# A change to a kernel

A Trainium2 kernel in Tile. Each change is traced through the code before it is run; then its result is given, and at the end why.

## The inputs

From the reference program:

~~~python
D_MODEL = 1024
BATCH = 1
SEQ = 1024
DEPTH = 2
DEC_BATCH = 8
DEC_SEQ = 4
PAST_LEN = 2048
PAGE_SIZE = 128
HEAD_DIM = 64
N_Q_HEADS = 8
N_KV_HEADS = 2
Q_PER_KV = N_Q_HEADS // N_KV_HEADS
ATTN_WIDTH = N_Q_HEADS * HEAD_DIM
KV_WIDTH = N_KV_HEADS * HEAD_DIM
WINDOW = 128
ROPE_THETA = 10000.0
ATTN_SCALE = HEAD_DIM ** -0.5
SSM_HEAD_DIM = 64
N_SSM_HEADS = 16
SSM_WIDTH = N_SSM_HEADS * SSM_HEAD_DIM
N_SSM_GROUPS = 2
HEADS_PER_GROUP = N_SSM_HEADS // N_SSM_GROUPS
D_STATE = 128
CONV_W = 4
CONV_DIM = SSM_WIDTH + 2 * N_SSM_GROUPS * D_STATE
SSD_CHUNK = 128
MIX_WIDTH = ATTN_WIDTH + SSM_WIDTH
SPLITS = [ATTN_WIDTH,
          ATTN_WIDTH + KV_WIDTH,
          ATTN_WIDTH + 2 * KV_WIDTH,
          ATTN_WIDTH + 2 * KV_WIDTH + SSM_WIDTH,
          ATTN_WIDTH + 2 * KV_WIDTH + SSM_WIDTH + CONV_DIM]
IN_PROJ_WIDTH = ATTN_WIDTH + 2 * KV_WIDTH + SSM_WIDTH + CONV_DIM + N_SSM_HEADS
D_FF = -(-8 * D_MODEL // (3 * 256)) * 256
EPS = 1e-6
def setup_inputs(seed: int = 0) -> dict:
    key = jax.random.key(seed)
    ks = jax.random.split(key, 24)
    f32 = jnp.float32
    def nrm(k, shape, scale):
        return jax.random.normal(k, shape, f32) * scale
    n_win = min(WINDOW, PAST_LEN)
    dt0 = jnp.exp(jax.random.uniform(ks[10], (DEPTH, N_SSM_HEADS), f32)
                  * (math.log(0.1) - math.log(0.001)) + math.log(0.001))
    return {
        'x_prompt': nrm(ks[0], (BATCH, SEQ, D_MODEL), 1.0),
        'x_sample': nrm(ks[1], (DEC_BATCH, DEC_SEQ, D_MODEL), 1.0),
        'cache_win_k': nrm(ks[2], (DEPTH, DEC_BATCH, n_win, N_KV_HEADS, HEAD_DIM), 1.0),
        'cache_win_v': nrm(ks[3], (DEPTH, DEC_BATCH, n_win, N_KV_HEADS, HEAD_DIM), 1.0),
        'state_conv': nrm(ks[4], (DEPTH, DEC_BATCH, CONV_W - 1, CONV_DIM), 1.0),
        'state_ssm': nrm(ks[5], (DEPTH, DEC_BATCH, N_SSM_HEADS, SSM_HEAD_DIM, D_STATE), 0.5),
        'norm_mix': 1.0 + nrm(ks[6], (DEPTH, D_MODEL), 0.02),
        'w_in': nrm(ks[7], (DEPTH, D_MODEL, IN_PROJ_WIDTH), D_MODEL ** -0.5),
        'q_norm': 1.0 + nrm(ks[8], (DEPTH, HEAD_DIM), 0.02),
        'k_norm': 1.0 + nrm(ks[9], (DEPTH, HEAD_DIM), 0.02),
        'sinks': nrm(ks[11], (DEPTH, N_Q_HEADS), 0.5),
        'conv_w': nrm(ks[12], (DEPTH, CONV_W, CONV_DIM), CONV_W ** -0.5),
        'conv_b': nrm(ks[13], (DEPTH, CONV_DIM), 0.01),
        'dt_bias': dt0 + jnp.log(-jnp.expm1(-dt0)),
        'a_log': jnp.log(jax.random.uniform(ks[14], (DEPTH, N_SSM_HEADS), f32, 1.0, 16.0)),
        'd_skip': 1.0 + nrm(ks[15], (DEPTH, N_SSM_HEADS), 0.1),
        'ssm_norm': 1.0 + nrm(ks[16], (DEPTH, SSM_WIDTH), 0.02),
        'w_out': nrm(ks[17], (DEPTH, MIX_WIDTH, D_MODEL), MIX_WIDTH ** -0.5),
        'norm_ffn': 1.0 + nrm(ks[18], (DEPTH, D_MODEL), 0.02),
        'w_gate_up': nrm(ks[19], (DEPTH, D_MODEL, 2 * D_FF), D_MODEL ** -0.5),
        'w_down': nrm(ks[20], (DEPTH, D_FF, D_MODEL), D_FF ** -0.5),
    }
def setup_inputs(seed=0):
    import zlib
    import numpy as np
    out = dict(_drawn_inputs(seed))
    spreads = {}
    factors = {'q_norm': 21.354, 'sinks': 42.914, 'conv_b': 2.899, 'ssm_norm': 2.88, 'norm_ffn': 3.295}
    for name, (base, spread) in spreads.items():
        noise = np.random.default_rng([zlib.crc32(name.encode()), seed]).standard_normal(out[name].shape)
        drawn = base * np.exp(spread * noise) if base else spread * noise
        out[name] = __import__('jax').numpy.asarray(drawn.astype(out[name].dtype))
    for name, factor in factors.items():
        out[name] = (out[name] * factor).astype(out[name].dtype)
    return out
~~~

## The kernel

This version passes the check below. Parts that the changes do not touch are left out, as marked.

~~~python
from collections import deque
from contextlib import ExitStack
import numpy as np
import concourse.bass as bass
import concourse.tile as tile
from concourse import mybir
from concourse._compat import with_exitstack
F32 = mybir.dt.float32
F32R = mybir.dt.float32r
I32 = mybir.dt.int32
AF = mybir.ActivationFunctionType
ALU = mybir.AluOpType
AX = mybir.AxisListType
P = 128
L = 2
D = 1024
S = 1024
NB = 8
NS = 32
T = S + NS
TW = 352
NT = 3
KD = 8
FF = 2816
EPS = 1e-6
THETA = 10000.0
PAST = 2048
NEG = -1e30
FBLOCKS = (5, 5, 4, 4, 4)
IN_ORDER = "d x10 x8 x0 x1 x2 z0 x3 z1 x11 z2 x9 x4 z3 x5 z4 x6 z5 x7 z6 v z7 k q0 q1 q2 q3".split()
LATE = [(0, 1), (1, 1), (2, 1), (3, 1), (4, 2), (6, 2)]
AHEAD = 1
WB = 5
BACC = dict(dynamic_dma_scratch_size=1024)
Q0, K0, V0, Z0, X0, DT0 = 0, 512, 640, 768, 1792, 3328
def _shape_constants():
# ... lines 37 to 61 left out
    pos = np.concatenate([np.arange(S), np.tile(PAST + np.arange(4), NB)]).astype(np.float32)
# ... lines 63 to 67 left out
CONST, COFF, COSSIN = _shape_constants()
class Flow:
    def __init__(self, tc):
        self.tc, self.anchor = tc, None
        self.queue, self.slow, self.soon, self.open = deque(), deque(), [], set()
    def push(self, name, gen, after=0):
        self.open.add(name)
        if after:
            self.soon.append([after, lambda: self.queue.append((name, gen))])
        else:
            self.queue.append((name, gen))
    def later(self, f, after=1):
        self.soon.append([after, f])
    def push_slow(self, name, gen):
        self.open.add(name)
        self.slow.append((name, gen))
    def step(self, queue=None):
        queue = self.queue if queue is None else queue
        while queue:
            name, gen = queue[0]
            try:
                next(gen)
                return
            except StopIteration:
                queue.popleft()
                self.open.discard(name)
# ... lines 94 to 108 left out
    def need(self, *names):
        while any(n in self.open for n in names):
            self.tick()
    def drain(self):
        while self.queue or self.soon or self.slow:
            self.tick()
def tsl(t):
    return slice(t * TW, (t + 1) * TW)
def psl(t):
    return slice(t * TW, min((t + 1) * TW, S))
@with_exitstack
def body(ctx: ExitStack, tc, A, outs):
    nc = tc.nc
    (y_p, y_s, o_wkp, o_wvp, o_convp, o_ssmp, o_wks, o_wvs, o_convs, o_ssms) = outs
    V, SC, G, TE, SY = nc.vector, nc.scalar, nc.gpsimd, nc.tensor, nc.sync
    sb = ctx.enter_context(tc.tile_pool(name="sb", bufs=1))
    ps = ctx.enter_context(tc.tile_pool(name="ps", bufs=1, space=bass.MemoryType.PSUM))
    dr = ctx.enter_context(tc.tile_pool(name="dr", bufs=1, space=bass.MemoryType.DRAM))
    count = [0]
    def mk(tag, shape, dtype=F32, bufs=1):
        count[0] += 1
        return sb.tile(shape, dtype, tag=tag, name=f"{tag}_{count[0]}", bufs=bufs)
    def slot(tag, shape, dtype=F32):
        return mk(tag, shape, dtype, 2 if tag[0] == "F" else 1)
    def bank(tag, bufs):
        count[0] += 1
        return ps.tile([P, 512], F32, tag=tag, name=f"{tag}_{count[0]}", bufs=bufs)
    def gbank():
        return bank("g", 3)
    def pbank():
        return bank("p", 5)
    def bigs():
        return [mk("big", [P, T], bufs=8) for _ in range(8)]
    cst = sb.tile([P, CONST.shape[1]], F32, name="cst")
# ... lines 143 to 145 left out
    def C(n):
        o, w = COFF[n]
        return cst[:, o:o + w]
# ... lines 149 to 151 left out
    def load_x(b):
        r = slot(("A0", "A1", "A2", "A3", "A4", "A5", "F3", "F3", "F2")[b], [P, D])
        if b < 8:
            SY.dma_start(out=r, in_=A["x_prompt"][0, b * P:(b + 1) * P, :])
        else:
            SY.dma_start(out=r[0:NS], in_=A["x_sample"].rearrange("b t d -> (b t) d"))
        xr.append(r)
    for b in range(3):
        load_x(b)
    vc = sb.tile([P, 176], F32, name="vc")
# ... lines 162 to 164 left out
    def col(i):
        return vc[:, i:i + 1]
    def g_mix(l, k): return col(l * 8 + k)
    def g_ffn(l, k): return col(16 + l * 8 + k)
    def g_ssm(l, k): return col(32 + l * 8 + k)
    def c_b(l, m): return col(48 + l * 12 + m)
    def g_q(l): return col(72 + l)
    def g_k(l): return col(74 + l)
    def c_w(l, w, m): return col(80 + (l * 4 + w) * 12 + m)
    flow = Flow(tc)
    flip = [0]
    def split(hi, lo, src, eng=None):
        SC.copy(hi, src)
        if eng is None:
            flip[0] += 1
            eng = V if flip[0] % 2 else G
        eng.tensor_tensor(lo, src, hi.bitcast(F32), op=ALU.subtract)
    wlist, wready, load = deque(), {}, [None]
    def load_next():
        k, (fill, nk, cw) = wlist.popleft()
        raw = mk("w", [P, nk, cw], bufs=WB)
        load[0] = fill(raw)
        hi = mk("whi", [P, nk, cw], F32R, bufs=3)
        lo = mk("w", [P, nk, cw], F32R, bufs=WB)
        SC.copy(hi, raw)
        G.tensor_tensor(lo, raw, hi.bitcast(F32), op=ALU.subtract)
        wready[k] = hi, lo
    def weights(key):
        while wlist and (key not in wready or len(wready) <= AHEAD):
            load_next()
        return wready.pop(key)
    def w_cols(w, l, r0, nk, c0, cw):
        src = w[l, r0:r0 + nk * P, c0:c0 + cw].rearrange("(k p) m -> p k m", p=P)
        return lambda raw: SY.dma_start(out=raw, in_=src)
    def mm3(out, w, c0, cw, xs, nk, start=True, stop=True):
        hi, lo = w
        c = slice(c0, c0 + cw)
        for k in range(nk):
            xh, xl = xs(k)
            TE.matmul(out, lhsT=hi[:, k, c], rhs=xh, start=(start and k == 0), stop=False)
            TE.matmul(out, lhsT=hi[:, k, c], rhs=xl, start=False, stop=False)
            TE.matmul(out, lhsT=lo[:, k, c], rhs=xh, start=False, stop=(stop and k == nk - 1))
    def act_tiles():
        return ([mk("ahi", [P, KD, TW], F32R, 3) for _ in range(NT)],
                [mk("alo", [P, KD, TW], F32R, 3) for _ in range(NT)])
    def rsqrt(tag, src, n, bufs=2, scale=1.0):
# ... lines 211 to 222 left out
    def rstd_of(sq, n):
        w = sq.shape[-1]
        q = w // 4
        pt = pbank()
        for c in range(4):
            TE.matmul(pt[0:q, 16 * c:16 * c + 1], lhsT=sq[:, c * q:(c + 1) * q], rhs=ones[:, 0:1], start=True, stop=True)
        return rsqrt("r4", pt[0:q, 0:64:16], n)
    def on_all(y):
        q = y.shape[0]
        pt = pbank()
        for c in range(4):
            TE.transpose(pt[:, c * q:(c + 1) * q], y[:, c:c + 1].to_broadcast([q, P]), ident[0:q, 0:q])
        return pt[:, 0:4 * q]
    def rstd_heads(sq):
        q = TW // 4
        pt = pbank()
        for c in range(4):
            TE.matmul(pt[0:q, 2 * c:2 * c + 2], lhsT=sq[:, c * q:(c + 1) * q], rhs=blk[:, 0:P:64], start=True, stop=True)
        return rsqrt("r8", pt[0:q, 0:8], 64)
    def on_heads(y):
        q = TW // 4
        pt = pbank()
        for a in range(2):
            ye = mk("R", [q, 4, 64], bufs=3)
            V.tensor_copy(ye, y[:, 4 * a:4 * a + 4].unsqueeze(2).to_broadcast([q, 4, 64]))
            for c in range(2):
                TE.transpose(pt[:, (2 * a + c) * q:(2 * a + c + 1) * q], ye[:, 2 * c:2 * c + 2, :].rearrange("p h d -> p (h d)"), ident[0:q, 0:q])
        return pt[:, 0:TW]
    def norm_sq(k, src, acc):
        if k == 0:
            SC.activation(acc, src, AF.Square)
        else:
            sq = mk("nsq", [P, TW], bufs=2)
            SC.activation(sq, src, AF.Square)
            V.tensor_tensor(acc, acc, sq, op=ALU.add)
    def norm_end(x, gcol, u, t, acc):
        r = on_all(rstd_of(acc, D))
        for k in range(KD):
            s = mk("nu", [P, TW], bufs=3)
            V.scalar_tensor_tensor(s, x[k][:, tsl(t)], gcol(k), r, op0=ALU.mult, op1=ALU.mult)
            split(u[0][t][:, k, :], u[1][t][:, k, :], s, G if k % 4 else V)
    def accs():
        return [mk("R", [P, 380], bufs=3)[:, 0:TW] for _ in range(NT)]
    def halves(u):
        return lambda t: lambda k: (u[0][t][:, k, :], u[1][t][:, k, :])
    def rows(pairs):
        return lambda t: lambda k: (pairs[k][0][:, tsl(t)], pairs[k][1][:, tsl(t)])
    def accumulate(x, name, nk, xs, norm=None, after=None):
        def one(m, t, w, c0):
            pt = gbank()
            mm3(pt[:, 0:TW], w, c0, P, xs(t), nk)
            d = x[m][:, tsl(t)]
            flow.anchor = V.tensor_tensor(d, pt[:, 0:TW], d, op=ALU.add)
            if norm:
                norm_sq(m, d, norm[2][t])
            flow.tick()
# ... lines 279 to 295 left out
    def spill(x, dst):
        for k in range(KD):
            SY.dma_start(out=dst[k * P:(k + 1) * P, :], in_=x[k])
    xd = [dr.tile([D, T], F32, name=f"xd{l}") for l in range(L)]
    acd = [dr.tile([16, S], F32, name=f"acd{l}") for l in range(L)]
    cbd = [dr.tile([2, 2, NS, P], F32, name=f"cbd{l}") for l in range(L)]
    for l in range(L):
        def win_cols(c0, cw=P, l=l):
            return w_cols(A["w_in"], l, 0, KD, c0, cw), KD, cw
        def q_cols(i, l=l):
            win = A["w_in"][l].rearrange("(k p) m -> p k m", p=P)
            def fill(raw):
                for g in range(2):
                    c0 = Q0 + g * 256 + i * 64
                    d = SY.dma_start(out=raw[:, :, g * 64:g * 64 + 64], in_=win[:, :, c0:c0 + 64])
                return d
            return fill, KD, P
        def attn_rows(m, n, l=l):
            def fill(raw):
                for g in range(2):
                    d = SY.dma_start(out=raw[64 * g:64 * g + 64],
                                 in_=A["w_out"][l, g * 256:g * 256 + 256, m * P:(m + n) * P].rearrange("(i p) m -> p i m", p=64))
                return d
            return fill, 4, n * P
# ... lines 320 to 344 left out
    s9 = sb.tile([P, 9], F32, name="s9")
    V.memset(s9, 0.0)
    rb = slot("F2", [P, T])
    for t in range(NT):
# ... lines 349 to 354 left out
        def rows_to_columns(src):
            pt = pbank()
            for i, m in enumerate(n):
                TE.transpose(pt[:, i * P:i * P + m], src(i)[0:m], ident[0:m, 0:m])
            return pt[:, 0:w]
# ... lines 360 to 364 left out
        for k in range(KD):
            s = mk("nu", [P, TW], bufs=3)
            V.scalar_tensor_tensor(s, x[k][:, tsl(t)], g_mix(0, k), rb[:, tsl(t)], op0=ALU.mult, op1=ALU.mult)
            split(u[0][t][:, k, :], u[1][t][:, k, :], s, V if k % 4 == 3 else G)
# ... lines 369 to 383 left out
    h16 = sb.tile([16, 8], F32, name="h16")
# ... lines 385 to 389 left out
    bc16 = sb.tile([P, 48], F32, name="bc16")
# ... lines 391 to 396 left out
    def sel(j):
        t = mk("sel", [16, 2, 64], bufs=2)
        G.tensor_copy(t, ident[0:16, 2 * j:2 * j + 2].unsqueeze(2).to_broadcast([16, 2, 64]))
        return t.rearrange("p h d -> p (h d)")
    dcol = sb.tile([P, 8, 2], F32, name="dcol")
    skc = sb.tile([P, 2, 2], F32, name="skc")
# ... lines 403 to 407 left out
    for j in range(8):
        TE.matmul(pt[:, 2 * j:2 * j + 2], lhsT=sel(j), rhs=h16[0:16, 4:6], start=True, stop=True)
    for g in range(2):
        TE.matmul(pt[:, 16 + 2 * g:18 + 2 * g], lhsT=selk[:, g].rearrange("p a i t -> p (a i t)"), rhs=h16[0:8, 6:8], start=True, stop=True)
    V.tensor_copy(dcol, pt[:, 0:16].rearrange("p (j l) -> p j l", j=8))
    V.tensor_scalar(skc, pt[:, 16:20].rearrange("p (j l) -> p j l", j=2), -1.0, None, op0=ALU.mult)
    spill(x, xd[0])
    for l in range(L):
        def proj(*parts):
            ws = [weights((l, p[0])) for p in parts]
            for t in range(NT):
                for w, p in zip(ws, parts):
                    pt = gbank()
                    mm3(pt[0:p[1], 0:TW], w, 0, p[1], halves(u)(t), KD)
                    p[2](t, pt)
                    flow.tick()
        dtT = slot("A4", [16, T])
        W = P + NS
        dt, acum, wdec, endx = mk("dt", [P, W]), mk("acum", [P, P]), mk("wdec", [P, P]), mk("endx", [P, P])
        sr = mk("sr", [16, 96 + P])
        def steps():
# ... lines 429 to 452 left out
            pt = pbank()
            TE.matmul(pt[:, 0:P], lhsT=tri, rhs=dtA, start=True, stop=True)
            TE.matmul(pt[:, P:2 * P], lhsT=ones, rhs=dtA, start=True, stop=True)
            V.tensor_copy(acum, pt[:, 0:P])
            V.tensor_tensor(wdec, pt[:, P:2 * P], acum, op=ALU.subtract)
            SC.activation(wdec, wdec, AF.Exp)
            V.tensor_tensor(wdec, wdec, dt[:, 0:P], op=ALU.mult)
# ... lines 460 to 471 left out
            V.tensor_copy(sr[:, 0:32], dts)
            V.tensor_tensor(sr[:, 32:64].rearrange("p (b t) -> p b t", t=4), sac[:, :, 3:4].to_broadcast([16, NB, 4]), sac, op=ALU.subtract)
            SC.activation(sr[:, 32:64], sr[:, 32:64], AF.Exp)
            V.tensor_tensor(sr[:, 32:64], sr[:, 32:64], dts, op=ALU.mult)
            SC.activation(sr[:, 64:96], sac.rearrange("p b t -> p (b t)"), AF.Exp)
            s4 = sr[:, 96:96 + P].rearrange("p (b q s) -> p b q s", b=NB, q=4)
            for q in range(4):
                V.tensor_tensor(s4[:, :, q, :], sac[:, :, q:q + 1].to_broadcast([16, NB, 4]), sac, op=ALU.subtract)
            V.tensor_scalar(sr[:, 96:], sr[:, 96:], 0.0, None, op0=ALU.min)
            SC.activation(sr[:, 96:], sr[:, 96:], AF.Exp)
# ... lines 482 to 492 left out
        def conv(m, dst):
            prev = [None]
            def evac(t, pt):
                n = min(TW, S - t * TW)
                R = mk("R", [P, 380], bufs=3)
# ... lines 498 to 517 left out
        def smalls(tag):
            return mk(tag, [P, 8, NS])
        xs3 = mk("xs3", [P, 3, 8, NS])
        xss, xdts, eacs = (xs3[:, i] for i in range(3))
        yin, yit, zs = (smalls(n) for n in ("yin", "yit", "zs"))
        xdds = mk("xdds", [P, 8, NS], bufs=2)
# ... lines 524 to 526 left out
        def prep(g, ct, bt):
# ... lines 528 to 531 left out
            for h in range(2):
                pt = pbank()
                p2 = pbank()
                for c in range(4):
                    sl = slice((h * 4 + c) * P, (h * 4 + c + 1) * P)
                    TE.transpose(pt[:, c * P:(c + 1) * P], bt[:, sl], ident)
                    TE.matmul(p2[:, c * P:(c + 1) * P], lhsT=bt[:, sl], rhs=ct[:, sl], start=True, stop=True)
                SC.copy(bk[:, h * 4:h * 4 + 4, :], pt.rearrange("p (c n) -> p c n", c=4))
                V.tensor_tensor(cm[:, h * 4:h * 4 + 4, :], p2.rearrange("p (c n) -> p c n", c=4),
                                tri.unsqueeze(1).to_broadcast([P, 4, P]), op=ALU.mult)
                yield
            pr = mk("nu", [P, NB, 4, 4], bufs=3)
            for b in range(NB):
                bs = slice(S + b * 4, S + b * 4 + 4)
# ... lines 546 to 548 left out
            for i, s in enumerate((bt, ct)):
                TE.transpose(pt[0:NS, i * P:(i + 1) * P], s[:, S:T], ident)
            tok = mk("nu", [NS, 2, P], bufs=3)
            V.tensor_copy(tok.rearrange("p a n -> p (a n)"), pt[0:NS, 0:2 * P])
            for i in range(2):
                SY.dma_start(out=cbd[l][i, g], in_=tok[:, i, :])
            pt = pbank()
            TE.matmul(pt[:, 0:P], lhsT=ones, rhs=pr.rearrange("p b q s -> p (b q s)"), start=True, stop=True)
            V.tensor_copy(cbs, pt[:, 0:P])
            yield
        def ssd(j):
            g, y = j // 4, ys[j]
            ct, bk, cm, cbs = groups[g]
            H = slot("A4", [P, 8, P])
            bcs, tts, xds, pys = {}, {}, {}, {}
            for hf in range(2):
# ... lines 565 to 576 left out
                for hh in range(2):
                    for c in range(4):
                        cc = (2 * j + hh) * 8 + hf * 4 + c
                        V.tensor_scalar(tt[:, hh, c * P:(c + 1) * P], bc[:, hh, c * P:(c + 1) * P],
                                        acum[:, cc:cc + 1], 0.0, op0=ALU.subtract, op1=ALU.min)
                SC.activation(tt, tt, AF.Exp)
                SC.activation(bc, bc, AF.Exp)
# ... lines 584 to 586 left out
            for hf in range(2):
                tt, xd2 = tts[hf], xds[hf]
                pS = pbank()
                for c in range(4):
                    TE.matmul(pS[:, c * P:(c + 1) * P], lhsT=bk[:, hf * 4 + c, :],
                              rhs=xd2[:, 1, c].rearrange("p h d -> p (h d)"), start=True, stop=True)
                for c in range(4):
                    ci = hf * 4 + c
# ... lines 595 to 603 left out
                for c in range(4):
                    q = slice(c * P, (c + 1) * P)
                    for hh in range(2):
                        TE.matmul(py[hh * 64:hh * 64 + 64, q], lhsT=xd2[:, 0, c, hh, :], rhs=tt[:, hh, q],
                                  start=(c == 0), stop=False)
                yield
            for hf in range(2):
                sl = slice(hf * 512, hf * 512 + 512)
                py, bc = pys[hf], bcs[hf]
                for c in range(4):
                    ci = hf * 4 + c
                    q = slice(c * P, (c + 1) * P)
                    for hh in range(2):
                        if ci:
                            TE.matmul(py[hh * 64:hh * 64 + 64, q], lhsT=H[:, ci - 1, hh * 64:hh * 64 + 64], rhs=bc[:, hh, q],
                                      start=False, stop=(c == 3))
                V.scalar_tensor_tensor(y[:, sl], y[:, sl], dcol[:, j, l:l + 1], py, op0=ALU.mult, op1=ALU.add)
                if hf == 0:
# ... lines 622 to 628 left out
        def ssd_samples(j):
# ... lines 630 to 633 left out
            pt = pbank()
            TE.matmul(pt[:, 0:96 + P], lhsT=se, rhs=sr, start=True, stop=True)
            V.tensor_tensor(xdts[:, j, :], xss[:, j, :], pt[:, 0:32], op=ALU.mult)
            V.tensor_tensor(xdds[:, j, :], xss[:, j, :], pt[:, 32:64], op=ALU.mult)
# ... lines 638 to 643 left out
        def both(j):
            s = ssd_samples(j)
            for i, _ in enumerate(ssd(j)):
                if i < 2:
                    next(s, None)
                yield
        def hpn(states, g, b):
            return states[l, b, 8 * g:8 * g + 8].rearrange("(j h) p n -> (h p) j n", h=2)
        def stream(g):
            for b in range(NB):
                for i in range(2):
                    sc = mk("sc", [P, 8, P])
                    SY.dma_start(out=sc[:, 0:2], in_=hpn(A["state_ssm"], g, b)[:, 2 * i:2 * i + 2])
                    SY.dma_start(out=sc[:, 2:6], in_=cbd[l][1, g, b * 4:b * 4 + 4].partition_broadcast(P))
                    yield
                    for jj in range(2):
                        j = 4 * g + 2 * i + jj
                        for t in range(4):
                            V.tensor_tensor_reduce(mk("mb", [P, P]), sc[:, jj], sc[:, 2 + t], 1.0, 0.0, ALU.mult, ALU.add, yiv[:, j, b, t:t + 1])
                        yield
        gaccs = {}
        def zgate(j):
            if j % 4 == 0:
                gaccs[j // 4] = slot("A3", [P, T])
            y, gacc = ys[j], gaccs[j // 4]
            def evac(t, pt):
                n = min(TW, S - t * TW)
                sz = mk("nu", [P, TW], bufs=3)
                SC.activation(sz[:, 0:n], pt[:, 0:n], AF.Silu)
                if n < TW:
                    SC.activation(zs[:, j, :], pt[:, n:TW], AF.Silu)
                ysl, ga = y[:, psl(t)], gacc[:, psl(t)]
                flow.anchor = V.tensor_tensor(ysl, ysl, sz[:, 0:n], op=ALU.mult)
                if j % 4 == 0:
                    SC.activation(ga, ysl, AF.Square)
                else:
                    SC.activation(sz[:, 0:n], ysl, AF.Square)
                    G.tensor_tensor(ga, ga, sz[:, 0:n], op=ALU.add)
            return f"z{j}", P, evac
        def gnorm(g):
            for t in range(NT):
                y = rstd_of(gaccs[g][:, psl(t)], 512)
                yield
                yield
                r = on_all(y)
                for j in range(4 * g, 4 * g + 4):
                    V.scalar_tensor_tensor(ys[j][:, psl(t)], ys[j][:, psl(t)], g_ssm(l, j), r, op0=ALU.mult, op1=ALU.mult)
                yield
        def xs(j):
            ys.append(mk("big", [P, T], bufs=8))
            proj(conv(j, ys[j]))
            flow.push(f"ssd{j}", both(j))
        def z(j):
            flow.need(f"ssd{j}")
            proj(zgate(j))
        ct = slot("A0", [P, T])
        bt = mk("big", [P, T], bufs=8)
        proj(("d", 16, lambda t, pt: V.tensor_scalar(dtT[:, tsl(t)], pt[0:16, 0:TW], h16[:, l:l + 1], None, op0=ALU.add)),
             conv(10, ct))
        flow.push("steps", steps())
        proj(conv(8, bt))
        flow.push("prep0", prep(0, ct, bt))
        xs(0)
        xs(1)
        flow.push_slow("str0", stream(0))
        with tc.issue_after(load[0].ins):
            SY.dma_start(out=o_wks[l, :, 0:124], in_=A["cache_win_k"][l, :, 4:128])
            SY.dma_start(out=o_wvs[l, :, 0:124], in_=A["cache_win_v"][l, :, 4:128])
        xs(2)
        z(0)
        xs(3)
        z(1)
        ct = slot("A5", [P, T])
        bt = mk("big", [P, T], bufs=8)
        proj(conv(11, ct))
        z(2)
        proj(conv(9, bt))
        flow.need("ssd3")
        flow.push("prep1", prep(1, ct, bt))
        xs(4)
        z(3)
        flow.push("gn0", gnorm(0))
        flow.push_slow("str1", stream(1))
        xs(5)
        z(4)
        xs(6)
        z(5)
        xs(7)
        z(6)
        vT = slot("A0", [P, T])
        proj(("v", P, lambda t, pt: SC.copy(vT[:, tsl(t)], pt[:, 0:TW])))
        z(7)
        flow.push("gn1", gnorm(1))
        vtok = slot("A1", [P, 8, P])
        vsm = mk("vsm", [NS, P])
        def vtoks():
            for h in range(2):
                pt = pbank()
                for c in range(4):
                    TE.transpose(pt[:, c * P:(c + 1) * P], vT[:, (h * 4 + c) * P:(h * 4 + c + 1) * P], ident)
                SC.copy(vtok[:, h * 4:h * 4 + 4, :], pt.rearrange("p (c n) -> p c n", c=4))
            pt = pbank()
            TE.transpose(pt[0:NS, 0:P], vT[:, S:T], ident)
            V.tensor_copy(vsm, pt[0:NS, 0:P])
        vtoks()
        cos = slot("F1", [P, T])
        sin = slot("F1", [P, T])
        SY.dma_start(out=cos, in_=A["cs"][0])
        SY.dma_start(out=sin, in_=A["cs"][1])
        rq = mk("rq", [P, 4, 8, 2])
        def rope(d, t):
            rot = mk("nu", [P, TW], bufs=3)
            for b in range(4):
                s = b ^ 1
                SC.copy(rot[b * 32:b * 32 + 32], d[s * 32:s * 32 + 32])
            V.tensor_tensor(d, d, cos[:, tsl(t)], op=ALU.mult)
            G.tensor_tensor(rot, rot, sin[:, tsl(t)], op=ALU.mult)
            V.tensor_tensor(d, d, rot, op=ALU.add)
        def kproj(t, pt):
            sq = mk("nsq", [P, TW], bufs=2)
            d = kT[:, tsl(t)]
            SC.activation(sq, pt[:, 0:TW], AF.Square)
            SC.copy(d, pt[:, 0:TW])
            def rest():
                y = rstd_heads(sq)
                def end():
                    V.scalar_tensor_tensor(d, d, g_k(l), on_heads(y), op0=ALU.mult, op1=ALU.mult)
                    rope(d, t)
                flow.later(end, 1)
            flow.later(rest, 0)
        def qproj(i):
            pq = []
            def evac(t, pt):
                sq = mk("nsq", [P, TW], bufs=2)
                d = qT[i][:, tsl(t)]
                SC.activation(sq, pt[:, 0:TW], AF.Square)
                SC.activation(d, pt[:, 0:TW], AF.Copy, scale=g_q(l))
                def rest():
                    if t == 0:
                        pq.append(pbank())
                    p = pq[0]
                    a, end = t * TW, min((t + 1) * TW, S)
                    while a < end:
                        n, r0 = a // P, a % P
                        m = min(end, (n + 1) * P) - a
                        TE.matmul(p[r0:r0 + m, 2 * n:2 * n + 2], lhsT=sq[:, a - t * TW:a - t * TW + m], rhs=blk[:, 0:P:64], start=True, stop=True)
                        a += m
                    if t == 2:
                        V.tensor_copy(rq[:, i].rearrange("p n g -> p (n g)"), rsqrt("rq", p[:, 0:16], 64, 1, -0.125))
                        pt = pbank()
                        TE.matmul(pt[:, 0:NS], lhsT=blk, rhs=sq[:, S - 2 * TW:TW], start=True, stop=True)
                        ds = qT[i][:, S:T]
                        V.tensor_tensor(ds, ds, rsqrt("rs", pt[:, 0:NS], 64, 1), op=ALU.mult)
                    rope(d, t)
                flow.later(rest)
            return f"q{i}", P, evac
        def sample_y():
            V.tensor_tensor(yin, yin, eacs, op=ALU.mult)
            V.tensor_tensor(yin, yin, yit, op=ALU.add)
            for j in range(8):
                V.scalar_tensor_tensor(yin[:, j, :], xss[:, j, :], dcol[:, j, l:l + 1], yin[:, j, :], op0=ALU.mult, op1=ALU.add)
            V.tensor_tensor(yin, yin, zs, op=ALU.mult)
            V.tensor_tensor(yit, yin, yin, op=ALU.mult)
            gs = mk("gs", [P, 2, NS])
            for g in range(2):
                V.tensor_reduce(gs[:, g, :], yit[:, 4 * g:4 * g + 4, :].rearrange("p j t -> p t j"), axis=AX.X, op=ALU.add)
            yield
            pt = pbank()
            TE.matmul(pt[:, 0:2 * NS], lhsT=ones, rhs=gs.rearrange("p g t -> p (g t)"), start=True, stop=True)
            r = rsqrt("rg", pt[:, 0:2 * NS], 512, 1)
            for j in range(8):
                V.scalar_tensor_tensor(ys[j][:, S:T], yin[:, j, :], g_ssm(l, j), r[:, (j // 4) * NS:(j // 4 + 1) * NS], op0=ALU.mult, op1=ALU.mult)
            yield
        def conv_states():
            for i in range(3):
                pt = pbank()
                for m in range(4):
                    TE.transpose(pt[0:27, m * P:(m + 1) * P], rc[:, i * 4 + m, :], ident)
                ro = slot("F2", [27, 512])
                V.tensor_copy(ro, pt[0:27, :])
                SY.dma_start(out=o_convp[l, 0, :, i * 512:(i + 1) * 512], in_=ro[0:3])
                SY.dma_start(out=o_convs[l, :, :, i * 512:(i + 1) * 512].rearrange("b t c -> (b t) c"), in_=ro[3:27])
                yield
        kT = slot("A0", [P, T])
        proj(("k", P, kproj))
        flow.push("cs", conv_states())
        qT = [slot(tag, [P, T]) for tag in ("A2", "A4", "A5", "A3")]
        proj(qproj(0))
        flow.need("str0", "str1")
        flow.push("sy", sample_y())
        proj(qproj(1))
        flow.need("gn1", "sy")
        mix = act_tiles()
        q3 = qproj(3)
        def mixed(t, pt):
            q3[2](t, pt)
            for j in range(8):
                split(mix[0][t][:, j, :], mix[1][t][:, j, :], ys[j][:, tsl(t)])
        proj(qproj(2), ("q3", P, mixed))
        mask = C("mask")
        smask = C("smask").rearrange("p (b k) -> p b k", b=2)
        sinkb = bc16[:, 32 + l * 8:40 + l * 8]
        def score(s, ps, keep, scale, sink, m):
            V.tensor_tensor_reduce(s, ps, keep, scale, sink, ALU.add, ALU.min, m)
        def softmax(s, m, sc):
            n, w = s.shape[1:3]
            den = mk("sd", [P, 4], bufs=2)
            for i in range(n):
                SC.activation(s[:, i], s[:, i], AF.Exp, bias=m[:, i:i + 1], scale=-1.0, accum_out=den[:, i:i + 1])
            V.reciprocal(den, den)
            for i in range(n):
                sc.tensor_scalar(s[:, i, 0:w - 1], s[:, i, 0:w - 1], den[:, i:i + 1], None, op0=ALU.mult)
        S_, PT_ = {}, {}
        kring = mk("xs3", [P, 3, 2, P], F32R)
        def places(n):
            return ((n - n % 2, n - 1 + n % 2) if n else (0,))
        def halves_of(n):
            b = slice(n * P, (n + 1) * P)
            qs2 = mk("sc", [P, 8, P], F32R) if n else None
            for g in range(2):
                r, o = slice(64 * g, 64 * g + 64), slice(64 - 64 * g, 128 - 64 * g)
                for i in range(4 if n else 0):
                    SC.copy(qs2[r, 4 * g + i, :], qT[i][r, b])
                    G.tensor_tensor(qs2[o, 4 * g + i, :], qT[i][r, b], qs2[r, 4 * g + i, :].bitcast(F32), op=ALU.subtract)
                SC.copy(kring[r, g, n % 2, :], kT[r, b])
                G.tensor_copy(kring[o, g, n % 2, :], kT[r, b])
                G.tensor_tensor(kring[r, 2, n % 2, :], kT[r, b], kring[r, g, n % 2, :].bitcast(F32), op=ALU.subtract)
            return qs2
        def scores(n, qs2):
            w = 256 if n else P
            for g in range(2):
                r = slice(64 * g, 64 * g + 64)
                s = S_[n, g] = slot(("F1", "F2")[g], [P, 4, 257])
                m = mk("sm", [P, 4], bufs=2)
                G.tensor_copy(s[:, :, w], sinkb[:, 4 * g:4 * g + 4])
                for i2 in range(2):
                    pt = pbank()
                    for i in range(2):
                        h = 2 * i2 + i
                        out = pt[:, i * 256:i * 256 + w]
                        if n:
                            TE.matmul(out, lhsT=qs2[:, 4 * g + h, :], rhs=kring[:, g].rearrange("p a k -> p (a k)"), start=True, stop=False)
                            TE.matmul(out, lhsT=qs2[r, 4 * g + h, :], rhs=kring[r, 2].rearrange("p a k -> p (a k)"), start=False, stop=True)
                        else:
                            TE.matmul(out, lhsT=qT[h][r, 0:P], rhs=kT[r, 0:P], start=True, stop=True)
                        c0 = P * (n % 2)
                        score(s[:, h, 0:w], out, mask[:, c0:c0 + w], rq[:, h, n, g:g + 1],
                              sinkb[:, 4 * g + h:4 * g + h + 1], m[:, h:h + 1])
                softmax(s[:, :, 0:w + 1], m, V)
        def transp(n):
            for g in range(2):
                s = S_.pop((n, g))
                pT = PT_[n, g] = slot("F3", [P, 2, 4, P])
                for h in range(len(places(n))):
                    pt = pbank()
                    for i in range(4):
                        TE.transpose(pt[:, i * P:(i + 1) * P], s[:, i, h * P:(h + 1) * P], ident)
                    (V.tensor_copy if g else SC.copy)(pT[:, h], pt.rearrange("p (i q) -> p i q", i=4))
        def pv(n):
            po = pbank()
            blocks = places(n)
            for h, kb in enumerate(blocks):
                for g in range(2):
                    TE.matmul(po[64 * g:64 * g + 64, :], lhsT=vtok[:, kb, 64 * g:64 * g + 64],
                              rhs=PT_[n, g][:, h].rearrange("p i q -> p (i q)"), start=(h == 0), stop=(h == len(blocks) - 1))
            for i in range(4):
                (V.tensor_copy if i % 2 else SC.copy)(qT[i][:, n * P:(n + 1) * P], po[:, i * P:(i + 1) * P])
        def attention():
            scores(0, halves_of(0))
            qs2 = halves_of(1)
            yield
            for n in range(8):
                if n < 7:
                    scores(n + 1, qs2)
                    yield
                transp(n)
                if n < 6:
                    qs2 = halves_of(n + 2)
                yield
                pv(n)
                yield
        def sample_attention():
            kc = slot("F2", [P, NB, P])
            SY.dma_start(out=kc, in_=A["cache_win_k"][l].rearrange("b k g d -> k b (g d)"))
            yield
            yield
            kcT = slot("F3", [P, NB, P])
            for h in range(2):
                pt = pbank()
                for c in range(4):
                    TE.transpose(pt[:, c * P:(c + 1) * P], kc[:, h * 4 + c, :], ident)
                SC.copy(kcT[:, h * 4:h * 4 + 4, :], pt.rearrange("p (c k) -> p c k", c=4))
            vcc = slot("F3", [P, NB, P])
            SY.dma_start(out=vcc, in_=A["cache_win_v"][l].rearrange("b k g d -> k b (g d)"))
            qs = mk("qs", [P, NB, 2, 4, 4])
            V.memset(qs, 0.0)
            for i in range(4):
                V.tensor_copy(qs[:, :, 0, i, :], qT[i][:, S:T].rearrange("p (b t) -> p b t", t=4))
            yield
            ss = slot("F2", [P, 4, 161])
            G.tensor_copy(ss[:, :, 160].rearrange("p (g b) -> p g b", g=2), skc[:, :, l:l + 1].to_broadcast([P, 2, 2]))
            m = mk("sm", [P, 4], bufs=2)
            for g in range(2):
                r = slice(64 * g, 64 * g + 64)
                pt = pbank()
                for bh in range(2):
                    for bb in range(4):
                        b = bh * 4 + bb
                        lq = qs[r, b].rearrange("p a i t -> p (a i t)")
                        for c0, rhs in ((0, kcT[r, b, :]), (P, kT[r, S:T])):
                            c0 += bh * 160
                            TE.matmul(pt[32 * bb:32 * bb + 32, c0:c0 + rhs.shape[-1]], lhsT=lq, rhs=rhs, start=True, stop=True,
                                      tile_position=(64 * g, 32 * bb))
                for bh in range(2):
                    a = 2 * g + bh
                    score(ss[:, a, 0:160], pt[:, bh * 160:bh * 160 + 160], smask[:, bh], -0.125, skc[:, g, l:l + 1], m[:, a:a + 1])
            softmax(ss, m, V)
            yield
            for n, c0 in ((P, S - P), (NS, S)):
                pt = pbank()
                TE.transpose(pt[0:n, 0:P], kT[:, c0:c0 + n], ident)
                wk = mk("ho", [P, P])
                V.tensor_copy(wk[0:n], pt[0:n, 0:P])
                if n == P:
                    SY.dma_start(out=o_wkp[l, 0].rearrange("k g d -> k (g d)"), in_=wk)
                    SY.dma_start(out=o_wvp[l, 0].rearrange("k g d -> k (g d)"), in_=vtok[:, 7, :])
                else:
                    for b in range(NB):
                        SY.dma_start(out=o_wks[l, b, 124:128].rearrange("k g d -> k (g d)"), in_=wk[b * 4:b * 4 + 4])
                        SY.dma_start(out=o_wvs[l, b, 124:128].rearrange("k g d -> k (g d)"), in_=vsm[b * 4:b * 4 + 4])
            yield
            p1, p2 = pbank(), pbank()
            for a in range(4):
                TE.transpose(p1[:, a * P:(a + 1) * P], ss[:, a, 0:P], ident)
                TE.transpose(p2[0:NS, a * P:(a + 1) * P], ss[:, a, P:160], ident)
            pcn = slot("F1", [P, 2, 4, P])
            SC.copy(pcn[:, 0], p1.rearrange("p (a q) -> p a q", a=4))
            SC.copy(pcn[0:NS, 1], p2[0:NS].rearrange("p (a q) -> p a q", a=4))
            yield
            po = pbank()
            for g in range(2):
                gsl = slice(64 * g, 64 * g + 64)
                TE.matmul(po[gsl, 0:2 * P], lhsT=vsm[:, gsl], rhs=pcn[0:NS, 1, 2 * g:2 * g + 2, :].rearrange("p a q -> p (a q)"), start=True, stop=False)
                for b in range(NB):
                    a, c0 = b // 4, 32 * (b % 4)
                    TE.matmul(po[gsl, a * P + c0:a * P + c0 + 16], lhsT=vcc[:, b, gsl], rhs=pcn[:, 0, 2 * g + a, c0:c0 + 16], start=False, stop=(b == NB - 1))
            ov = po[:, 0:2 * P].rearrange("p (b z i t) -> p z i b t", b=NB, z=2, i=4)
            for i in range(4):
                V.tensor_copy(qT[i][:, S:T].rearrange("p (b t) -> p b t", t=4), ov[:, 0, i])
            yield
        flow.push("satt", sample_attention(), after=1)
        flow.push("att", attention(), after=1)
        x = bigs()
        for m in range(8):
            SY.dma_start(out=x[m], in_=xd[l][m * P:(m + 1) * P, :])
        def one_ssm(m, w):
            for t in range(NT):
                pt = gbank()
                mm3(pt[:, 0:TW], w, 0, P, halves(mix)(t), 8)
                d = x[m][:, tsl(t)]
                V.tensor_tensor(d, pt[:, 0:TW], d, op=ALU.add)
                flow.tick(2 if (m * 3 + t) % 4 == 3 else 1)
        for m in range(6):
            one_ssm(m, weights((l, "ssm", m)))
        flow.need("att", "satt")
        ohl = [(slot(th, [P, T], F32R), slot(tl, [P, T], F32R)) for th, tl in (("F1", "F1"), ("F2", "F2"), ("F3", "F3"), ("A0", "A1"))]
        for t in range(NT):
            for i in range(4):
                split(ohl[i][0][:, tsl(t)], ohl[i][1][:, tsl(t)], qT[i][:, tsl(t)])
        one_ssm(6, weights((l, "ssm", 6)))
        u = act_tiles()
        acc = accs()
        for m in range(8):
            ws = [weights((l, "ssm", 7))] if m == 7 else []
            ws.append(weights((l, "attn", m)))
            for t in range(NT):
                pt = gbank()
                if m == 7:
                    mm3(pt[:, 0:TW], ws[0], 0, P, halves(mix)(t), 8, stop=False)
                mm3(pt[:, 0:TW], ws[-1], 0, P, rows(ohl)(t), 4, start=(m < 7))
                d = x[m][:, tsl(t)]
                flow.anchor = V.tensor_tensor(d, pt[:, 0:TW], d, op=ALU.add)
                norm_sq(m, d, acc[t])
                if m == 7:
                    flow.later(lambda t=t, l=l: norm_end(x, lambda k: g_ffn(l, k), u, t, acc[t]), 0)
                flow.tick()
        def hpair(f, hh, hl, swap):
            ws = [weights((l, "gu", part, f)) for part in range(2)]
            sg = {}
            order = [(p, t) for t in range(NT) for p in range(2)] if swap else [(p, t) for p in range(2) for t in range(NT)]
            for part, t in order:
                pt = gbank()
                mm3(pt[:, 0:TW], ws[part], 0, P, halves(u)(t), KD)
                if part == 0:
                    sg[t] = mk("R", [P, 380], bufs=3)[:, 0:TW]
                    SC.activation(sg[t], pt[:, 0:TW], AF.Silu)
                else:
                    flow.anchor = V.tensor_tensor(sg[t], sg[t], pt[:, 0:TW], op=ALU.mult)
                    split(hh[:, tsl(t)], hl[:, tsl(t)], sg[t])
                flow.tick()
        def new_states():
            for g in range(2):
                for b in range(NB):
                    sb_ = slot("F3", [P, 2, 4, P])
                    st, bb = sb_[:, 0], sb_[:, 1]
                    SY.dma_start(out=st, in_=hpn(A["state_ssm"], g, b))
                    SY.dma_start(out=bb, in_=cbd[l][0, g, b * 4:b * 4 + 4].partition_broadcast(P))
                    for jj in range(4):
                        j = 4 * g + jj
                        V.tensor_scalar(st[:, jj, :], st[:, jj, :], eends[:, j, b:b + 1], None, op0=ALU.mult)
                        for t in range(4):
                            V.scalar_tensor_tensor(st[:, jj, :], bb[:, t, :], xdds[:, j, b * 4 + t:b * 4 + t + 1], st[:, jj, :], op0=ALU.mult, op1=ALU.add)
                        yield
                    SY.dma_start(out=hpn(o_ssms, g, b), in_=st)
        out_tags = deque(("F3", "F3", "A4", "F2", "sc"))
        def out_half(b, h):
            w = P if b < 8 else NS
            yt = slot(out_tags[0], [P, 512])
            out_tags.rotate(-1)
            pt = pbank()
            for k in range(4):
                TE.transpose(pt[0:w, k * P:(k + 1) * P], x[h * 4 + k][:, b * P:b * P + w], ident)
            (V.tensor_copy if b % 2 else SC.copy)(yt[0:w], pt[0:w, :])
            dst = y_p[0, b * P:b * P + P] if b < 8 else y_s.rearrange("b t d -> (b t) d")
            SY.dma_start(out=dst[:, h * 512:h * 512 + 512], in_=yt[0:w])
        def out_halves(h, blocks):
            for b in blocks:
                out_half(b, h)
                yield
        def out_blocks(t):
            if t is None:
                flow.push("oa", out_halves(0, range(9)))
            else:
                flow.push(f"o{t}", out_halves(1, ((0, 1), (2, 3, 4), (5, 6, 7, 8))[t]), after=1)
        flow.later(lambda g=new_states(): flow.push_slow("st", g), after=45)
        flow.open.add("st")
        f0 = 0
        for ib, nf in enumerate(FBLOCKS):
            hs = []
            for i in range(nf):
                hh = slot(f"A{i}", [P, T], F32R)
                hl = slot(("A5", "F1", "F1", "F2", "F2")[i], [P, T], F32R)
                hpair(f0 + i, hh, hl, f0 + i == 0)
# ... lines 1087 to 1100 left out
_INS = ["x_prompt", "x_sample", "cache_win_k", "cache_win_v", "state_conv", "state_ssm", "norm_mix", "w_in", "q_norm",
        "k_norm", "sinks", "conv_w", "conv_b", "dt_bias", "a_log", "d_skip", "ssm_norm", "w_out", "norm_ffn",
        "w_gate_up", "w_down"]
_OUTS = [(1, S, D), (NB, 4, D), (L, 1, 128, 2, 64), (L, 1, 128, 2, 64), (L, 1, 3, 1536), (L, 1, 16, 64, 128),
         (L, NB, 128, 2, 64), (L, NB, 128, 2, 64), (L, NB, 3, 1536), (L, NB, 16, 64, 128)]
def build(nc, shapes):
    A = {n: nc.dram_tensor(f"in_{n}_dram", s, F32, kind="ExternalInput").ap() for n, s in shapes.items()}
    outs = [nc.dram_tensor(f"out_{i}_dram", s, F32, kind="ExternalOutput").ap() for i, s in enumerate(_OUTS)]
    with tile.TileContext(nc, schedule_with_timeline_sim=True) as tc:
        body(tc, A, outs)
def kernel(**inputs):
    import concourse.bacc as bacc
    from concourse.bass_utils import run_bass_kernel_spmd
    nc = bacc.Bacc("TRN2", target_bir_lowering=False, num_devices=1, **BACC)
    host = {n: np.ascontiguousarray(inputs[n]) for n in _INS}
    host["const"], host["cs"] = CONST, COSSIN
    build(nc, {n: a.shape for n, a in host.items()})
    r = run_bass_kernel_spmd(nc, [{f"in_{n}_dram": a for n, a in host.items()}], core_ids=[0])
    return tuple(r.results[0][f"out_{i}_dram"] for i in range(len(_OUTS)))
~~~

## The check

Each version is built for the chip and then run in the instruction-level simulator with its race detector on. The run must end, and the outputs must be finite and agree with the reference within bounds. A version can fail by a data race, a semaphore race, a deadlock, NaN or inf, wrong values, a read of memory that it has not written, or a refusal by the build. The simulator fills memory that was never written with NaN and refuses most reads of bytes that still belong to an earlier tile. Tile gives a tile its slot at its first write; tiles of one tag take their slots in the order in which the code first writes them, while other ready work may be reordered; a deadlock over slots is found when the kernel is built.

## Change 1, to the kernel above

~~~diff
--- before.py
+++ after.py
@@ -855,6 +855,7 @@
                 sc.tensor_scalar(s[:, i, 0:w - 1], s[:, i, 0:w - 1], den[:, i:i + 1], None, op0=ALU.mult)
         S_, PT_ = {}, {}
         kring = mk("xs3", [P, 3, 2, P], F32R)
+        klow = (kring[:, 2], mk("nu", [P, 2, P], F32R, bufs=3))
         def places(n):
             return ((n - n % 2, n - 1 + n % 2) if n else (0,))
         def halves_of(n):
@@ -867,7 +868,8 @@
                     G.tensor_tensor(qs2[o, 4 * g + i, :], qT[i][r, b], qs2[r, 4 * g + i, :].bitcast(F32), op=ALU.subtract)
                 SC.copy(kring[r, g, n % 2, :], kT[r, b])
                 G.tensor_copy(kring[o, g, n % 2, :], kT[r, b])
-                G.tensor_tensor(kring[r, 2, n % 2, :], kT[r, b], kring[r, g, n % 2, :].bitcast(F32), op=ALU.subtract)
+                for rr in (r, o):
+                    G.tensor_tensor(klow[g][rr, n % 2, :], kT[r, b], kring[r, g, n % 2, :].bitcast(F32), op=ALU.subtract)
             return qs2
         def scores(n, qs2):
             w = 256 if n else P
@@ -883,7 +885,7 @@
                         out = pt[:, i * 256:i * 256 + w]
                         if n:
                             TE.matmul(out, lhsT=qs2[:, 4 * g + h, :], rhs=kring[:, g].rearrange("p a k -> p (a k)"), start=True, stop=False)
-                            TE.matmul(out, lhsT=qs2[r, 4 * g + h, :], rhs=kring[r, 2].rearrange("p a k -> p (a k)"), start=False, stop=True)
+                            TE.matmul(out, lhsT=qs2[:, 4 * g + h, :], rhs=klow[g].rearrange("p a k -> p (a k)"), start=False, stop=True)
                         else:
                             TE.matmul(out, lhsT=qT[h][r, 0:P], rhs=kT[r, 0:P], start=True, stop=True)
                         c0 = P * (n % 2)
~~~

### Trace

1. Hunks in order.
   - Hunk 1 adds `klow = (kring[:, 2], mk("nu", [P, 2, P], F32R, bufs=3))`. It is a view of plane 2 of `kring` plus a new tile of tag "nu", 2·128·4 = 1024 bytes per partition.
   - Hunk 2 replaces one Pool subtraction per g with two, into `klow[g][r, n % 2, :]` and `klow[g][o, n % 2, :]`.
   - Hunk 3 changes the second score matmul from 64 rows (`qs2[r]`, `kring[r, 2]`) to all 128 rows (`qs2[:, ...]`, `klow[g]`). Its PSUM output is unchanged.

2. Space and shape of the new tile. Other "nu" tiles are `[P, TW]` F32, 352·4 = 1408 bytes, also with `bufs=3`, so 1024 bytes fits the slot and the pool does not grow. Mixed F32 and F32R in one tag already occurs at "w" (`raw` and `lo`). `kring[:, 2]` of `[P, 3, 2, P]` is `[128, 2, 128]`, the same shape as the new tile, and both rearrange "p a k" to 256 columns.

3. Does g=1 still overwrite or read plane 2 of `kring`? For g=0, r is 0:64 and o is 64:128, so `klow[0]` now fills all of plane 2. For g=1, r is 64:128 and o is 0:64, and both go to the separate tile. Planes 0 and 1 remain `kring[:, g]`. No byte is shared between the two groups.

4. Are all bytes written before the first read? `attention` calls `scores(0, halves_of(0))`, then `halves_of(1)`. With n=0 the scores take the `else` branch, reading `qT` and `kT` only. By `scores(1)`, index 0 (trip 0) and index 1 (trip 1) have both partition halves written for both g. In `qs2`, `halves_of(1)` writes `qs2[r, 4g+i]` by ScalarE and `qs2[o, 4g+i]` by Pool for i = 0..3, so the full-height stationary operand is defined as well.

5. Middle and last trips. At loop n=3, `scores(4, qs2)` reads indices 0 (block 4) and 1 (block 3); then `halves_of(5)` overwrites index 1 after those reads in program order, and Tile orders the write after them. `scores(5)` then reads block 4 at 0 and block 5 at 1, matching `places(5)` = (4, 5). At n=5 `halves_of(7)` is the final write, and at n=6 `scores(7)` is the last read. The block order agrees with the unchanged first matmul.

6. Pool operands. The added write has inputs `kT[r, b]` and `kring[r, g, n % 2, :]`, both SBUF starting at the same partition, and output at o. The `qs2[o, ...]` subtraction has the same input/output partition shift. The Trainium skill warns that successive Pool instructions do not synchronise the Q7 cores. Here, however, the input `kring[r, g]` comes from `SC.copy`; the neighbouring Pool copy writes `kring[o, g]`, which neither subtraction reads. Tile supplies the cross-engine wait on the ScalarE copy.

7. Arithmetic. The first matmul gives qhi·khi on rows r and qlo·k on rows o. The second formerly added qhi·klo. It now adds that on r and qlo·klo on o, since rows o of `klow[g]` hold `kT[r] - kring[r, g]`. If the F32R copy of k on o is rounded, the new term completes the product. The addition is a product of two rounding residuals, and a large `q_norm` scales it no differently from the score itself. Values stay inside any bound that tolerated omitting or including it.

8. PSUM group. The opening matmul has `start=True, stop=False` over columns `i*256:i*256+256`; the second has `start=False, stop=True` over the same columns and partitions. Both now use the full array height, so no row tile of differing size remains. For i=1 the opening clears the bank's bits after group i=0 has finished, leaving its data, as the Trainium skill states for first_mm.

9. Can holding one "nu" slot through attention deadlock? `klow[1]` gets its slot at its first write in `halves_of(0)` and is released after `scores(7)`. Two slots remain. Any leftover `rope` from `flow.later(rest)` uses one short-lived `rot`. `sample_attention`, `one_ssm` and the attention generator create no "nu" tile. The next long user, `norm_end`, is queued after `flow.need("att", "satt")`, hence after every read. SSD and prep users end before `flow.need("gn1", "sy")`. The bodies of `tick` and `rsqrt` are left out; nothing printed makes attention wait for a second "nu" tile. Layer 1 takes a fresh tile with the same lifetime.

10. Weighing: no fault was met. The riskiest new access is the 128-row read of `klow[1]` in `scores(1)`, closed by `for rr in (r, o):` over both indices before it; the held slot is closed by `flow.need("att", "satt")`. The forecast is that the version passes.

Verdict before the run: it passes the check (chance of passing: 91 in 100).

### Result

The version passed the check. It also gave the right result on a Trainium2 chip.

## Why change 1 passed

A near version was refused by the build:

~~~text
ValueError: Not enough space for pool "sb" with 223.625 kb per partition, max_allocated=0 in MemoryType.SB. There was 222.8740234375 kb per partition left
  Pool allocated at kernel.py:124
  line 1118, in kernel: build(nc, {n: a.shape for n, a in host.items()})
  line 1111, in build: body(tc, A, outs)
~~~

From that version to this one:

~~~diff
--- before.py
+++ after.py
@@ -855,5 +855,6 @@
                 sc.tensor_scalar(s[:, i, 0:w - 1], s[:, i, 0:w - 1], den[:, i:i + 1], None, op0=ALU.mult)
         S_, PT_ = {}, {}
-        kring = mk("xs3", [P, 4, 2, P], F32R)
+        kring = mk("xs3", [P, 3, 2, P], F32R)
+        klow = (kring[:, 2], mk("nu", [P, 2, P], F32R, bufs=3))
         def places(n):
             return ((n - n % 2, n - 1 + n % 2) if n else (0,))
@@ -868,6 +869,6 @@
                 SC.copy(kring[r, g, n % 2, :], kT[r, b])
                 G.tensor_copy(kring[o, g, n % 2, :], kT[r, b])
-                for rows_ in (r, o):
-                    G.tensor_tensor(kring[rows_, 2 + g, n % 2, :], kT[r, b], kring[r, g, n % 2, :].bitcast(F32), op=ALU.subtract)
+                for rr in (r, o):
+                    G.tensor_tensor(klow[g][rr, n % 2, :], kT[r, b], kring[r, g, n % 2, :].bitcast(F32), op=ALU.subtract)
             return qs2
         def scores(n, qs2):
@@ -885,5 +886,5 @@
                         if n:
                             TE.matmul(out, lhsT=qs2[:, 4 * g + h, :], rhs=kring[:, g].rearrange("p a k -> p (a k)"), start=True, stop=False)
-                            TE.matmul(out, lhsT=qs2[:, 4 * g + h, :], rhs=kring[:, 2 + g].rearrange("p a k -> p (a k)"), start=False, stop=True)
+                            TE.matmul(out, lhsT=qs2[:, 4 * g + h, :], rhs=klow[g].rearrange("p a k -> p (a k)"), start=False, stop=True)
                         else:
                             TE.matmul(out, lhsT=qT[h][r, 0:P], rhs=kT[r, 0:P], start=True, stop=True)
~~~

The tight resource is SBUF. The full-height low part needs a second `[P, 2, P]` plane, 2·128·4 = 1024 bytes per partition. Where that plane is placed decides the case.

The near version widened `kring` to `mk("xs3", [P, 4, 2, P], F32R)`, 4096 bytes. By the language's pool rule a tag's slots take the size of its largest tile. Here the other "xs3" tile, `[P, 3, 8, NS]`, is 3·8·32·4 = 3072 bytes, so the tag grew by 1 KiB. The message gives 223.625 kb wanted against about 222.874 kb left, a shortfall of about 0.751 kb. Without that 1 KiB the pool is 222.625 kb, about 0.249 kb under the limit.

The passing line `klow = (kring[:, 2], mk("nu", [P, 2, P], F32R, bufs=3))` keeps `kring` at 3072 bytes. It puts the extra plane in a tag whose slots already hold `[P, TW]` tiles of 352·4 = 1408 bytes, so no tag grows.

The borrowed slot is then held through attention. No printed code in that span needs all three "nu" slots, and `flow.need("att", "satt")` stands ahead of `norm_end`, the next repeated user. Both halves of the new plane are written for indices 0 and 1 before `scores(1)` reads them.

The trace in hindsight. One detail of step 2 is false: not every other "nu" tile is `[P, TW]`, since `pr` and `tok` are "nu" tiles of 512 and 1024 bytes per partition; the 1408-byte tiles still set the slot size, so its conclusion holds. Step 2 decided it: 1024 bytes in a 1408-byte "nu" slot, so the pool does not grow. It did not show how thin the margin was; the message puts it at about 0.249 kb. Step 9 closed the held slot, partly on left-out `tick` and `rsqrt`; the build and the run settle that no slot deadlock arises. Step 7's claim that values stay inside "any bound" was a guess, since no bound is printed; the check and the chip result settle it for these inputs. Steps 4 and 5 recount correctly: `places(5)` is (4, 5), `halves_of(7)` is the last write and `scores(7)` the last read.

To carry over. When a change adds a plane to an on-chip tile in a nearly full pool, compare the bytes of the whole tile that holds the plane, the plane included, with the largest other tile of its tag, then check that the code running while it is held can work with the slots left.
